# A change to a kernel

A Trainium2 kernel in Tile. Each change is traced through the code before it is run; then its result is given, and at the end why.

## The inputs

From the reference program:

~~~python
D_MODEL = 1024
BATCH = 1
SEQ = 1024
DEPTH = 2
DEC_BATCH = 8
DEC_SEQ = 1
PAST_LEN = 8192
PAGE_SIZE = 128
N_A_LAYERS = (DEPTH + 1) // 2
N_C_LAYERS = DEPTH // 2
A_HEADS = 4
A_DK = 128
A_DV = 128
A_KW = A_HEADS * A_DK
A_WIDTH = A_HEADS * A_DV
A_CHUNK = 32
B_WIDTH = D_MODEL - A_WIDTH
SC_WIDTH = 3
EVEN_SPLITS = (A_KW, 2 * A_KW, 2 * A_KW + A_WIDTH, 2 * A_KW + 2 * A_WIDTH,
               2 * A_KW + 2 * A_WIDTH + B_WIDTH, 2 * A_KW + 2 * A_WIDTH + 2 * B_WIDTH)
IN_EVEN = 2 * A_KW + 2 * A_WIDTH + 3 * B_WIDTH
M_INNER = 2 * D_MODEL
M_HEADDIM = 64
M_HEADS = M_INNER // M_HEADDIM
M_STATE = 128
M_GROUPS = 4
M_HPG = M_HEADS // M_GROUPS
M_CONV = 4
M_CHUNK = 64
M_GN = M_GROUPS * M_STATE
M_CONV_DIM = M_INNER + 2 * M_GN
IN_ODD = M_INNER + M_CONV_DIM + M_HEADS
D_FF = 4 * D_MODEL
EPS = 1e-6
kernel_name = 'hybrid_hgrn2_shortconv_ssd_step'
~~~

The reference program's inputs, by name, type and shape:

~~~text
x_prompt: float32 [1, 1024, 1024]
x_sample: float32 [8, 1, 1024]
c_prompt: float32 [1, 1024]
c_sample: float32 [8, 1024]
state_hgrn: float32 [1, 8, 4, 128, 128]
state_shortconv: float32 [1, 8, 2, 512]
state_ssm: float32 [1, 8, 32, 64, 128]
state_mconv: float32 [1, 8, 3, 3072]
ada_w: float32 [2, 1024, 6144]
ada_b: float32 [2, 6144]
norm_mix: float32 [2, 1024]
norm_mlp: float32 [2, 1024]
norm_final: float32 [1024]
w_in_even: float32 [1, 1024, 3584]
hgrn_lb: float32 [2, 512]
hgrn_gnorm: float32 [1, 128]
sc_w: float32 [1, 3, 512]
w_out_even: float32 [1, 1024, 1024]
w_in_odd: float32 [1, 1024, 5152]
mconv_w: float32 [1, 4, 3072]
mconv_b: float32 [1, 3072]
dt_bias: float32 [1, 32]
a_log: float32 [1, 32]
d_skip: float32 [1, 32]
m_norm: float32 [1, 2048]
w_out_odd: float32 [1, 2048, 1024]
mlp_w1: float32 [2, 1024, 4096]
mlp_w2: float32 [2, 4096, 1024]
~~~

## The kernel

This version passes the check below. Parts that the changes do not touch are left out, as marked.

~~~python
from contextlib import ExitStack
import concourse.bass as bass
import concourse.tile as tile
from concourse import mybir
from concourse._compat import with_exitstack
F32 = mybir.dt.float32
F32R = mybir.dt.float32r
BF16 = mybir.dt.bfloat16
I32 = mybir.dt.int32
AF = mybir.ActivationFunctionType
ALU = mybir.AluOpType
P = 128
D = 1024
KT = 8
T = 1024
NS = 8
TT = T + NS
EPS = 1e-6
NFF = 32
BLK = ((0, 256, 256), (256, 264, 256), (520, 512, 512), (0, 520, 512))
# ... lines 21 to 26 left out
N2, N3E, N3O, N3M = 8, 14, 6, 8
# ... lines 28 to 39 left out
def unit_order():
# ... lines 41 to 45 left out
    for l in range(2):
        if l == 1:
            o += odd_order()
        for c in range(NFF // 4):
            o += [(f"w1{l}", 4 * c + j) for j in range(4)] + [(f"w2{l}", 4 * c + j) for j in range(4)]
# ... lines 51 to 53 left out
    z = lambda i: [("o", 4 * (i % 4) + m) for m in range(4)]
    out = lambda i: [("oo", 4 * (i % 4) + m) for m in range(4)]
    o = [("dt", 0)] + bcx(0)
    for i in range(8):
        if i == 3:
            o += z(3) + out(2) + [("dt", 0)] + bcx(4)
        else:
            o += (bcx(i + 1) if i < 7 else []) + z(i) + (out(i - 1) if i else [])
    return o + out(7)
HX = TT // 2
# ... lines 64 to 73 stand in the diff
    o = []
    units = unit_order()
# ... lines 76 to 82 stand in the diff
class Background:
    def __init__(self):
        self.gens = []
        self.width, self.rate, self.due = 2, 1.0, 0.0
    def add(self, g, first=False):
        self.gens.insert(0 if first else len(self.gens), g)
        return g
    def step(self, g):
        if next(g, self) is self:
            self.gens.remove(g)
    def tick(self, n=1):
        self.due += n * self.rate
        while self.due >= 1.0:
# ... lines 96 to 98 left out
    def drain(self, *which):
        for g in which:
            while g in self.gens:
                self.step(g if self.width == 1 else self.gens[0])
@with_exitstack
def kernel_body(ctx: ExitStack, tc: tile.TileContext, A: dict):
    nc = tc.nc
    V, S, PE = nc.vector, nc.scalar, nc.tensor
    cst = ctx.enter_context(tc.tile_pool(name="cst", bufs=1))
    big = ctx.enter_context(tc.tile_pool(name="big", bufs=1))
    wp = ctx.enter_context(tc.tile_pool(name="wp", bufs=1))
    tp = ctx.enter_context(tc.tile_pool(name="tp", bufs=1))
    dr = ctx.enter_context(tc.tile_pool(name="dr", bufs=1, space=bass.MemoryType.DRAM))
    class Phase:
# ... lines 113 to 125 stand in the diff
    def t3(w=W2, dt=F32):
        t = ph.pool.tile([P, W2], dt, name="t3", tag="t3", bufs=ph.n3)
        return t[:, :w]
    def sm(w):
# ... lines 130 to 151 stand in the diff
    ct = cst.tile([P, KT, 32], F32, name="ct")
    dma(ct, A["cT"])
    dma(cv, A["cvec"])
    dma(cm, A["cmat"])
    def vec(name, i=0, w=1):
        o = _V[name][0]
        return cv[:, o + i:o + i + w]
    ident = cm[:, 0:128]
    cmask = cm[:, 128:256]
    dmask = cm[:, 256:384].bitcast(I32)
# ... lines 162 to 169 left out
    def new_x(dt=F32):
        return big.tile([P, KT, TT], dt, name="x", tag="x")
    x = new_x()
    table = [None]
    def act(out, in_, func, **kw):
        if func in (AF.Exp, AF.Ln):
            if table[0] != "le":
                tc.keep_in_program_order(S.preload_act_table_set("natural_log_exp_and_others"))
                table[0] = "le"
        elif func in (AF.Sigmoid, AF.Silu):
            table[0] = func
# ... lines 181 to 187 stand in the diff
            if todo:
                i, k = todo.pop(0)
                rs = [alloc(512) for _ in range(4)]
                for j, raw in enumerate(rs):
                    dma(raw, A["ada"][i + j][:, k * 512:k * 512 + 512])
                raws.append(rs)
        load()
# ... lines 195 to 205 stand in the diff
            pm = psm()
            for q in range(4):
                PE.transpose(pm[:, q * P:q * P + P], st[:, q * P:q * P + P], ident)
            i0 = 48 * l + 16 * g
            V.tensor_add(mod[:, i0:i0 + 16, :].rearrange("p (j q) b -> p j q b", q=4),
                         pm.rearrange("p (q j b) -> p j q b", q=4, j=4)[:, :, :, 0:9],
                         vec("adab", i0, 16).rearrange("p (j q) -> p j q", q=4).unsqueeze(3)
                         .broadcast_to([P, 4, 4, 9]))
            yield
    ada = [iter(())]
    def ada_steps(n):
        for _ in range(n):
            next(ada[0], None)
    def mi(l, comp):
        return l * 48 + comp * 8
    def make_amod(l, comp, nname, a=None, ks=slice(0, KT)):
        if a is None:
            a = cst.tile([P, KT, 9], F32, name="am", tag="am", bufs=2)
        i, n = mi(l, comp) + ks.start, ks.stop - ks.start
# ... lines 225 to 228 left out
    WIDX = {}
    for u in unit_order():
        if u not in WIDX:
            WIDX[u] = len(WIDX)
    wpos = [0]
    units = []
    limit = [0]
    def load_unit(kind, idx):
        raw = wp.tile([P, 1024], F32, name="raw", tag="raw", bufs=2)
        dma(raw, A["W"][WIDX[(kind, idx)]])
# ... lines 239 to 260 stand in the diff
            r[q] = t3(512)
            V.tensor_add(r[q], *((a11, a21) if q == 7 else (a12, s2)))
        return r.pop(q)
    def prep(kind, idx):
        pool, sfx, n = wp, "", 3
        if ph.extra_w:
            ph.nw += 1
            if ph.nw % (3 + ph.extra_w) < ph.extra_w:
                pool, sfx, n = ph.pool, "x", ph.extra_w
        if (kind[:2], idx) == ("w2", NFF - 1):
            t = big.tile([P, 4160], F32R, name="wx", tag="hB", bufs=2)
            hi, lo = t[:, 0:1024], t[:, 1024:2048]
            raw = load_unit(kind, idx)
            S.copy(hi, raw)
            V.tensor_sub(lo, raw, hi.bitcast(F32))
            return hi, lo
# ... lines 277 to 284 stand in the diff
            return hi, lo
        raw = load_unit(kind, idx)
        S.copy(hi, raw)
        V.tensor_sub(lo, raw, hi.bitcast(F32))
        return hi, lo
    def need(kind, idx):
# ... lines 291 to 297 stand in the diff
        return u
    def mm3(pt, trip, first=True, last=True):
        n = len(trip)
        for i, (wh, wl, xh, xl) in enumerate(trip):
            PE.matmul(pt, wh, xh, start=first and i == 0, stop=False)
            PE.matmul(pt, wh, xl, start=False, stop=False)
            PE.matmul(pt, wl, xh, start=False, stop=last and i == n - 1)
    def new_h(hf, tag=None):
        n = HALF_N[hf]
        tag = tag or ("hA", "hB")[hf]
        hh = big.tile([P, KT, n], F32R, name="hh", tag=tag, bufs=2, padded_shape=[P, KT, 520])
        hl = big.tile([P, KT, n], F32R, name="hl", tag=tag, bufs=2, padded_shape=[P, KT, 520])
# ... lines 310 to 315 left out
    def h_trip(unit, b, ks=range(KT)):
        hi, lo = unit
        return [(hi[:, k * P:k * P + P], lo[:, k * P:k * P + P]) + hsl(k, b) for k in ks]
    def gemm_h(unit, b):
        pt = pg()[:, :BLK[b][1]]
        mm3(pt, h_trip(unit, b))
        return pt
    def rms(sq, n):
        out = []
        for o, w in ((0, n),) if n <= 512 else ((0, 256), (256, n - 256)):
            pt = psm()
            PE.matmul(pt[:, :w], ones, sq[:, o:o + w], start=True, stop=True)
            out.append((o, w, pt))
        return out
    def newton(pts, n, cnt, l=None):
        l = t2(n) if l is None else l
        v = t2(n)
# ... lines 333 to 336 left out
        q = t2(n)
        S.activation(q, l, AF.Square)
        V.tensor_mul(q, q, v)
        V.scalar_tensor_tensor(l, q, 3.0, l, op0=ALU.subtract, op1=ALU.mult)
        return l
    class Norm:
        def __init__(self, b):
            self.b, self.acc, self.prev = b, None, None
        def add(self, m):
            s, n, _ = BLK[self.b]
            if self.acc is None:
                self.acc = t2(n)
                S.activation(self.acc, x[:, m, s:s + n], AF.Square)
            else:
                q = t2(n)
                S.activation(q, x[:, m, s:s + n], AF.Square)
                V.tensor_add(self.acc, self.acc, q)
        def rstd(self, r=None):
            s, n, _ = BLK[self.b]
            return newton(rms(self.acc, n), n, D, r)
        def finish(self, am, shi):
            for _ in self.finish_gen(am, shi):
                pass
        def finish_gen(self, am, shi, r=None):
            s, n, npr = BLK[self.b]
            if r is None:
# ... lines 363 to 365 left out
            for k in range(KT):
                q = t2(npr)
                V.scalar_tensor_tensor(q, x[:, k, s:s + npr], am[:, k, 0:1], r[:, :npr], op0=ALU.mult, op1=ALU.mult)
                hs = hh[:, k, o:o + npr]
                S.activation(hs, q, AF.Identity, bias=mod[:, shi + k, 0:1])
                V.scalar_tensor_tensor(hl[:, k, o:o + npr], q, mod[:, shi + k, 0:1], hs.bitcast(F32),
# ... lines 372 to 374 left out
            if npr < n:
                q = sm(64).rearrange("p (k b) -> p k b", b=NS)
                V.tensor_mul(q, x[:, :, 512:520], r[:, npr:n].unsqueeze(1).broadcast_to([P, KT, NS]))
                V.tensor_mul(q, q, am[:, :, 1:9])
                V.tensor_add(q, q, mod[:, shi:shi + 8, 1:9])
                hs = hh[:, :, o + npr:o + n]
                S.copy(hs, q)
                V.tensor_sub(hl[:, :, o + npr:o + n], q, hs.bitcast(F32))
    class Resid:
        def __init__(self, gi):
            self.gi = gi
            self.acc = tp.tile([P, KT, NS], F32, name="racc", tag="racc", bufs=2)
            V.memset(self.acc, 0.0)
        def add(self, m, b, pt):
            s, n, npr = BLK[b]
            V.scalar_tensor_tensor(x[:, m, s:s + npr], pt[:, :npr], mod[:, self.gi + m, 0:1], x[:, m, s:s + npr],
                                   op0=ALU.mult, op1=ALU.add)
            if npr < n:
                V.tensor_add(self.acc[:, m, :], pt[:, npr:n], self.acc[:, m, :])
        def fin_sample(self, m):
            V.tensor_mul(self.acc[:, m, :], self.acc[:, m, :], mod[:, self.gi + m, 1:9])
            V.tensor_add(x[:, m, 512:520], x[:, m, 512:520], self.acc[:, m, :])
    def out_tile(ws, srcs, res, m, b):
        n = BLK[b][1]
        pt = pg()
        mm3(pt[:, :n], [w + s(b) for w, s in zip(ws, srcs)])
        res.add(m, b, pt[:, :n])
    def out_seq(ws, srcs, res):
        seq = [(m, b) for m in range(KT) for b in range(3)]
        seq[:6] = [(0, 0), (0, 1), (1, 0), (1, 1), (0, 2), (1, 2)]
        for i, (m, b) in enumerate(seq):
            out_tile(ws(m), srcs, res, m, b)
            if i % 2:
                bg.tick()
    def late(nm, gen):
        for m in range(KT):
# ... lines 411 to 416 stand in the diff
            nm = Norm(g) if last(g) else None
            for m in range(KT):
                for b in GRP[g]:
                    out_tile(ws(m), srcs, res, m, b)
                if 1 in GRP[g]:
                    res.fin_sample(m)
                if nm and g not in lazy:
                    nm.add(m)
                if g != 0 or m == 1:
                    bg.tick()
            if nm:
                gen = last(g)(nm)
                hgen[g] = bg.add(late(nm, gen) if g in lazy else gen)
    def rows(units):
        return lambda m: [(hi[:, m * P:m * P + P], lo[:, m * P:m * P + P]) for hi, lo in units]
# ... lines 432 to 434 left out
    FW = 1040
    def new_ff():
        return (ph.pool.tile([P, FW], F32R, name="ffh", tag="ffh", bufs=ph.nff),
                ph.pool.tile([P, FW], F32R, name="ffl", tag="ffl", bufs=ph.nff))
    def ff_src(ff):
        return lambda b: (ff[0][:, BLK[b][0]:BLK[b][0] + BLK[b][1]], ff[1][:, BLK[b][0]:BLK[b][0] + BLK[b][1]])
    def split_to(hi, lo, src):
        S.copy(hi, src)
        V.tensor_sub(lo, src, hi.bitcast(F32))
    M = {}
    xd = dr.tile([P, KT, TT], F32, name="xd")
    def spill(b):
        s, n, _ = BLK[b]
        for k in range(0, KT, 2):
            dma_aux(xd[:, k:k + 2, s:s + n], x[:, k:k + 2, s:s + n])
    def mlp_norm(nm, am, shi, r=None):
        b = nm.b
        s, n, npr = BLK[b]
        if b == 3:
            M["B1"] = [big.tile([P, KT, HX], F32R, name="hh", tag="hA", bufs=2, padded_shape=[P, KT, 520])
                       for _ in range(2)]
        if r is None:
            r = nm.rstd()
            yield
        if npr < n:
            q = x[:, :, 512:520]
            V.tensor_mul(q, q, r[:, npr:n].unsqueeze(1).broadcast_to([P, KT, NS]))
            V.tensor_mul(q, q, am[:, :, 1:9])
            V.tensor_add(q, q, mod[:, shi:shi + 8, 1:9])
        for k in range(KT):
# ... lines 465 to 467 left out
            if b == 3:
                split_to(M["B1"][0][:, k], M["B1"][1][:, k], x[:, k, 0:HX])
            if k % 2:
                yield
    def mlp_sums():
        hs = lambda k, i: x[:, k, i * HX:i * HX + HX]
        Q = [big.tile([P, KT, HX], F32R, name="hh", tag="hB", bufs=2, padded_shape=[P, KT, 520]) for _ in range(2)]
        R = [ph.pool.tile([P, KT, HX], F32R, name="hr", tag="hr", bufs=2, padded_shape=[P, KT, 520]) for _ in range(2)]
        B1 = M["B1"]
        M["Q"], M["R"] = Q, R
        M[1] = [(B1[0][:, k], B1[1][:, k]) for k in range(4)]
        M[2] = [(B1[0][:, 4 + k], B1[1][:, 4 + k]) for k in range(4)]
        M[3] = [(Q[0][:, k], Q[1][:, k]) for k in range(4)]
        M[7] = [(Q[0][:, 4 + k], Q[1][:, 4 + k]) for k in range(4)]
        M[5] = [(R[0][:, k], R[1][:, k]) for k in range(4)]
        M[6] = [(R[0][:, 4 + k], R[1][:, 4 + k]) for k in range(4)]
        yield
        h2 = lambda k, i: x[:, k:k + 2, i * HX:i * HX + HX]
        o2 = lambda t, k: (t[0][:, k:k + 2], t[1][:, k:k + 2])
        for k in (0, 2):
            V.tensor_sub(h2(k, 1), h2(4 + k, 1), h2(k, 1))
            V.tensor_add(h2(k, 0), h2(k, 0), h2(k, 1))
            split_to(*o2(R, 4 + k), h2(k, 0))
            yield
# ... lines 492 to 497 stand in the diff
            split_to(*o2(R, k), h2(4 + k, 1))
            yield
        ts = [t2(HX) for _ in range(4)]
        for k in range(4):
            V.tensor_sub(ts[k], hs(k, 0), hs(4 + k, 0))
        yield
        X = M["X"] = new_x(F32R)
        M[4] = [(X[:, k, 0:HX], X[:, k, HX:TT]) for k in range(4)]
        for k in range(4):
# ... lines 507 to 513 stand in the diff
        v2 = lambda a: a.rearrange("p (a t) -> p a t", a=2)
        saved, keep, U = {}, {}, {}
        stage = [0]
        def ff_out(m, half, src, sign):
            r = src
            S.activation(r, r, AF.Relu, scale=sign)
            S.activation(r, r, AF.Square)
            if stage[0] is None:
                hi, lo = t2(HX, F32R), t2(HX, F32R)
                split_to(hi, lo, r)
                for i, a in enumerate((hi, lo)):
                    dma_aux(fd[m][:, i, half * HX:half * HX + HX], a)
            else:
                k = 4 + stage[0] % 4
                stage[0] += 1
                hi, lo = (M["X"][:, k, i * HX:i * HX + HX] for i in range(2))
                split_to(hi, lo, r)
                dma_aux(fd[m][:, :, half * HX:half * HX + HX], v2(M["X"][:, k]))
        def product(w, q, pt):
            o, (hi, lo) = w
            for hb in range(2):
                c = slice(hb * HX // 2, (hb + 1) * HX // 2)
                mm3(pt[:, hb, 0:HX // 2], [(hi[:, o + k * P:o + k * P + P], lo[:, o + k * P:o + k * P + P],
                                            M[q][k][0][:, c], M[q][k][1][:, c]) for k in range(4)])
        def load_ff(c):
# ... lines 539 to 556 stand in the diff
                sums = bg.add(mlp_sums())
# ... lines 558 to 614 stand in the diff
                    ws = quads({j: need(f"w2{l}", 4 * c + j)})
                    for m in (2 * j, 2 * j + 1):
                        for b in range(3):
                            out_tile(ws(m), srcs, res, m, b)
                            bg.tick()
            else:
                out_last(quads([need(f"w2{l}", 4 * c + j) for j in range(4)]), srcs, res, lorder, last)
    lbt = cst.tile([P, 4], F32, name="lbt")
    lbo = cst.tile([P, 4], F32, name="lbo")
    def hgrn_consts():
# ... lines 625 to 642 left out
    def hgrn_gen(h, hf, st, carry, ff):
# ... lines 644 to 646 left out
        f = st.pop("f")
        V.tensor_scalar(f, f, lbo[:, h:h + 1], lbt[:, h:h + 1], op0=ALU.mult, op1=ALU.add)
        k = t3(n)
# ... lines 650 to 656 left out
        V.tensor_tensor_scan(B, scanm, B, 0.0, op0=ALU.mult, op1=ALU.add)
# ... lines 658 to 665 left out
        o = t3(n)
        dm = o[:, :512]
        V.tensor_sub(v8(dm), B8, B8[:, :, 31:32].broadcast_to([P, 8, 64]))
        kd = t3(512)
        act(kd, dm, AF.Exp, scale=-1.0)
        ge = t3(512)
# ... lines 672 to 674 left out
        xx = t3(512)
# ... lines 676 to 680 left out
        q = st.pop("q")
        q4 = v4(q[:, :512])
        if hf == 0:
            qs = sm(8)
            V.tensor_copy(qs, q[:, 512:520])
# ... lines 686 to 691 left out
        at = k[:, :512]
# ... lines 693 to 695 left out
        pa = psm()
# ... lines 697 to 700 left out
        px = psm()
        for sb in range(4):
            PE.matmul(px[0:64, sb * 64:sb * 64 + 64], x4[:, sb, 0:64], x4[:, sb, 64:P], start=True, stop=True)
        S.copy(at4[0:64, :, 64:P], px[0:64, 0:256].rearrange("p (a t) -> p a t", t=64))
        yield
        while "v" not in st:
            yield
        vt = st.pop("v")
        pt = psm()
        for sb in range(4):
            PE.transpose(pt[:, sb * P:sb * P + P], vt[:, sb * P:sb * P + P], ident)
        if hf == 0:
            vd = dr.tile([NS, P], F32, name="vd", tag="vd", bufs=2)
            dma(vd.rearrange("b p -> p b"), vt[:, 512:520])
        vn = vt[:, :512]
        S.copy(vn, pt)
        pt = psm()
# ... lines 718 to 720 left out
        S.copy(kn, pt)
        yield
        pd = psm()
        for sb in range(4):
            PE.matmul(pd[:, sb * P:sb * P + P], kn[:, sb * P:sb * P + P], vn[:, sb * P:sb * P + P],
                      start=True, stop=True)
        Ss = []
        Sh = t3(512)
        yield
        for sb in range(4):
            Ss.append(carry.get("S"))
            Sn = Sh[:, sb * P:sb * P + P]
            if Ss[-1] is None:
                V.tensor_copy(Sn, pd[:, 0:P])
            else:
                V.scalar_tensor_tensor(Sn, Ss[-1], dec[:, sb:sb + 1], pd[:, sb * P:sb * P + P],
# ... lines 737 to 740 left out
        if hf == 0:
            vb = [t2(512), t2(512)]
# ... lines 743 to 745 left out
        po = psm()
        for sb in range(4):
            c = slice(sb * P, sb * P + P)
            PE.matmul(po[:, c], vn[:, c], at[:, c], start=True, stop=Ss[sb] is None)
            if Ss[sb] is not None:
                PE.matmul(po[:, c], Ss[sb], B[:, c], start=False, stop=True)
        S.copy(o[:, :512], po)
        yield
        if hf == 0:
            stts = []
            for qq in range(2):
                stt = t2(512)
# ... lines 758 to 764 left out
                stts.append(stt)
                yield
            pq = psm()
            for b in range(NS):
                PE.matmul(pq[:, b:b + 1], stts[b // 4][:, (b % 4) * P:(b % 4) * P + P], qs[:, b:b + 1],
# ... lines 770 to 772 left out
            S.copy(o[:, 512:520], pq[:, 0:8])
        while "g" not in st:
            yield
        g = st.pop("g")
        t0 = 520 * hf
        sq = t2(n)
# ... lines 779 to 784 left out
        V.scalar_tensor_tensor(r, r, gnh, g, op0=ALU.mult, op1=ALU.mult)
        yield
        split_to(ff[0][:, t0:t0 + n], ff[1][:, t0:t0 + n], r)
    def head(h, ff):
        carry = {}
        gens = []
        for hf in range(2):
            st = {}
            if hf and h == 0:
                bg.drain(hgen.pop(2))
            def evac(name, func):
                st["new" + name] = t3(HALF_N[hf])
                def ev(b, o, n, pt):
                    d = st["new" + name][:, o:o + n]
                    if func is None:
                        S.copy(d, pt)
# ... lines 801 to 804 left out
                    if b != 0:
                        st[name] = st.pop("new" + name)
                return ev
            def run(name, kind_idx, func):
                u = need(*kind_idx)
                unit_gemm(u, HALF_BLKS[hf], evac(name, func))
            if h == 0 and hf == 0:
                us = [need("e", h), need("e", 4 + h)]
                evs = [evac("q", None), evac("f", AF.Sigmoid)]
                pts = [(i, b, pg()[:, :BLK[b][1]]) for i in range(2) for b in range(2)]
                for ks in (range(4), range(4, KT)):
# ... lines 816 to 823 left out
            gens.append(bg.add(hgrn_gen(h, hf, st, carry, ff)))
# ... lines 825 to 827 left out
    def conv_uv(j):
        cgs = [t3(HALF_N[hf]) for hf in range(2)]
        w = lambda tap: vec("scw", tap * 4 + j)
        def ev_c(b, o, n, pt):
            S.copy(cgs[HALF[b]][:, o:o + n], pt)
        unit_gemm(need("e", 20 + j), (0, 1, 2), ev_c)
        us, outs = {}, []
        def ev_h(b, o, n, pt):
            hf = HALF[b]
            if hf not in us:
                us[hf] = t3(HALF_N[hf] + 2)
# ... lines 839 to 858 left out
            outs.append(c)
        unit_gemm(need("e", 24 + j), (0, 1, 2), ev_h)
# ... lines 861 to 868 left out
    def even_mixer(res, last):
# ... lines 870 to 877 left out
        bg.drain(*g01)
        out_seq(rows([need("eo", 0), need("eo", 1)]), [ff_src(f) for f in fa], res)
# ... lines 880 to 882 left out
        bg.drain(*g23)
        out_seq(rows([need("eo", 2), need("eo", 3)]), [ff_src(f) for f in fb], res)
        fa = [new_ff(), new_ff()]
        unit_gemm(need("e", 16), (0, 1, 2), conv_gate(c0, fa[0]))
        unit_gemm(need("e", 17), (0, 1, 2), conv_gate(c1, fa[1]))
        c0 = conv_uv(2)
        c1 = conv_uv(3)
        out_seq(rows([need("eo", 4), need("eo", 5)]), [ff_src(f) for f in fa], res)
        fa = [new_ff(), new_ff()]
        u0, u1 = need("e", 18), need("e", 19)
# ... lines 893 to 895 left out
        bg.width = 1
        out_last(rows([need("eo", 6), need("eo", 7)]), [ff_src(f) for f in fa], res, (3, 2), last, (2,))
# ... lines 898 to 903 left out
    def dtile(w=136):
        t = ph.pool.tile([P, 136], F32, name="dtr", tag="dtr", bufs=4)
        return t[:, :w]
    def odd_dt(hf, o):
        u = need("dt", 0)
        nt = 128 if hf else 136
        raw = dtile(nt)
        hs3 = ph.pool.tile([P, 4, P], F32, name="hs3", tag="hs3", bufs=2)
        def ev(b, oo, n, pt):
            r0 = OFF[b] // P
            for rr in range(BLK[b][2] // P):
                r = r0 + rr
                S.activation(raw[32 * r:32 * r + 32, 0:P], pt[32 * r:32 * r + 32, rr * P:rr * P + P], AF.Identity,
                             bias=vec("dtb")[32 * r:32 * r + 32])
            if b == 1:
                S.activation(raw[:, P:nt], pt[:, 256:264], AF.Identity, bias=vec("dtb"))
        unit_gemm(u, HALF_BLKS[hf], ev)
        e, q, z = dtile(nt), dtile(nt), dtile(nt)
        S.activation(e, raw, AF.Abs)
        act(e, e, AF.Exp, scale=-1.0)
        V.tensor_scalar(q, e, 2.0, None, op0=ALU.add)
# ... lines 925 to 930 left out
        V.scalar_tensor_tensor(q, q, 1.0, z, op0=ALU.add, op1=ALU.mult)
        V.tensor_scalar(q, q, 2.0, None, op0=ALU.mult)
        dtt = z
        V.scalar_tensor_tensor(dtt, raw, 0.0, q, op0=ALU.max, op1=ALU.add)
        da = e
        V.tensor_scalar(da, dtt, na, None, op0=ALU.mult)
        cs = raw
        V.tensor_tensor_scan(cs[:, 0:P], ones, da[:, 0:P], 0.0, op0=ALU.mult, op1=ALU.add)
        csd = dr.tile([P, P], F32, name="csd", tag="csd", bufs=2)
# ... lines 940 to 942 left out
        esd = dr.tile([P, P], F32, name="esd", tag="esd", bufs=2)
        dma(esd, ecs)
        cdd = dr.tile([P, 1], F32, name="cdd", tag="cdd", bufs=2)
# ... lines 946 to 951 left out
        if hf == 0:
# ... lines 953 to 957 left out
            o.dts = ph.pool.tile([P, 2, 16, NS], F32, name="dts")
# ... lines 959 to 962 left out
        def rest():
            yield
            yield
            pt = psm()
# ... lines 967 to 971 left out
        return bg.add(rest())
    def odd_conv(hf, t, unit, dst):
        n = HALF_N[hf]
        raw = t3(n + 3)
# ... lines 976 to 978 left out
        if hf == 0:
            V.memset(raw[:, 0:3], 0.0)
        else:
            V.tensor_copy(raw[:, 0:3], halo[:, t, :])
        def ev(b, o, nb, pt):
            S.copy(raw[:, 3 + o:3 + o + nb], pt)
# ... lines 985 to 987 left out
            for tap in (2, 1, 0):
                V.scalar_tensor_tensor(acc[:, 0:512], raw[:, tap:tap + 512], w(tap), acc[:, 0:512],
# ... lines 990 to 994 left out
        V.tensor_copy(halo[:, t, :], raw[:, 512:515])
        if hf == 0:
            V.tensor_copy(mxs[:, t, :], raw[:, 515:523])
    def odd_bcx(hf, g, o, before):
# ... lines 999 to 1002 left out
        for i in range(6):
            if i == 2:
                before()
            odd_conv(hf, ts[i], need("o", 16 + ts[i]), dst[i])
            silus.append(dst[i])
# ... lines 1008 to 1012 left out
    def odd_ssd(hf, g, o):
# ... lines 1014 to 1020 left out
        def load(r):
            hs = 32 * r + 8 * g
            Rs = []
            for q in range(2):
                R = t2(512)
                dma(R, o.csd[hs + 4 * q:hs + 4 * q + 4].rearrange("(o h) t -> o (h t)", o=1).broadcast_to([P, 512]))
                Rs.append(R)
            return Rs
        def load_e(r):
            hs = 32 * r + 8 * g
            if hf == 0 and r == 0:
                return None
            E = t2(512)
            for hh in range(2):
                ev = o.esd[hs:hs + 8].rearrange("(m h) t -> h m t", h=2)[hh:hh + 1]
# ... lines 1036 to 1038 left out
        pb = psm()
        for r in range(4):
            PE.transpose(pb[:, r * P:r * P + P], Bt[:, r * P:r * P + P], ident)
        Bn = t3(512)
        S.copy(Bn, pb)
        pc = psm()
# ... lines 1045 to 1047 left out
        cb = t3(512)
        V.tensor_mul(a4(cb), a4(pc), cmask.unsqueeze(1).broadcast_to([P, 4, P]))
        Rs = load(0)
        yield
        for r in range(4):
            c = slice(r * P, r * P + P)
            hs = 32 * r + 8 * g
            first = hf == 0 and r == 0
            nat8 = lambda i: o.nat[:, i, hs:hs + 8].unsqueeze(2).broadcast_to([P, 8, 64])
            px = psm()
            for m in range(4):
                PE.transpose(px[:, m * P:m * P + P], xt[m][:, c], ident)
            for q, R in enumerate(Rs):
                for hh in range(4):
                    S.activation(R[:, hh * P:hh * P + P], R[:, hh * P:hh * P + P], AF.Relu,
                                 bias=o.nat[:, 1, hs + 4 * q + hh:hs + 4 * q + hh + 1], scale=-1.0)
                act(R, R, AF.Exp, scale=-1.0)
            xd = t2(512)
            V.tensor_mul(v8(xd), v8(px), nat8(0))
            xw = t2(512)
            V.tensor_mul(v8(xw), v8(xd), nat8(2))
            for R in Rs:
                V.tensor_mul(a4(R), a4(R), cb[:, c].unsqueeze(1).broadcast_to([P, 4, P]))
# ... lines 1071 to 1073 left out
            yd = psm()
# ... lines 1075 to 1079 left out
            if not first:
                yo = psm()
                for m in range(4):
                    PE.matmul(yo[:, m * P:m * P + P], St[:, m * P:m * P + P], Ct[:, c], start=True, stop=True)
            dS = psm()
            PE.matmul(dS, Bn[:, c], xw, start=True, stop=True)
            if r < 3:
                Rs = load(r + 1)
# ... lines 1088 to 1091 left out
            else:
                V.tensor_mul(v8(St), v8(St), o.cd[:, hs:hs + 8].unsqueeze(2).broadcast_to([P, 8, 64]))
# ... lines 1094 to 1102 left out
    def alternate(*gs):
        gs = list(gs)
        while gs:
            for g in list(gs):
                if next(g, None_) is None_:
# ... lines 1108 to 1111 left out
    def odd_sample(g, o):
        par = 4 * (g % 2)
        ds = []
        for i in range(2):
            d = dr.tile([NS, P], F32, name="bcd", tag="bcd", bufs=4)
            dma(d.rearrange("b p -> p b"), o.bcz[:, par + i, 512:520])
            ds.append(d)
        yield
        yield
        dx = tp.tile([P, 4, 16], F32, name="dx", tag="dx", bufs=2)
        for q in range(2):
            bc = []
            for i in range(2):
                t = t3(512)
                dma(t, ds[i][4 * q:4 * q + 4].rearrange("(o b) p -> o (b p)", o=1).broadcast_to([P, 512]))
                bc.append(t)
            for m in range(4):
# ... lines 1129 to 1132 left out
                stt = t2(512)
# ... lines 1134 to 1147 left out
    def odd_z(hf, g, o):
        par = 4 * (g % 2)
        n = HALF_N[hf]
        for m in range(4):
            z = o.bcz[:, (2, 3, 6, 7)[m], 0:n]
            def ev(b, oo, nb, pt):
                S.copy(z[:, oo:oo + nb], pt)
            unit_gemm(need("o", 4 * g + m), HALF_BLKS[hf], ev)
            silus.append(z)
    def odd_norm(hf, g, o, srcs, spare=False):
# ... lines 1158 to 1160 left out
        for m in range(4):
            y = o.xy[:, par + m, 0:n]
            V.tensor_mul(y, y, o.bcz[:, (2, 3, 6, 7)[m], 0:n])
            q = t2(n)
            S.activation(q, y, AF.Square)
            if acc is None:
# ... lines 1167 to 1175 left out
        if spare:
            fs = [(t3(512, F32R), t2(512, F32R)) for _ in range(4)]
# ... lines 1178 to 1180 left out
        for m in range(4):
# ... lines 1182 to 1188 left out
            def src(b, f=f, f0=f0):
# ... lines 1190 to 1192 left out
            srcs.append(src)
            if m == 1:
                yield
    def odd_mixer(res, norm_half, last):
        nonlocal halo, mst, mxs
        halo = ph.pool.tile([P, 24, 3], F32, name="halo")
        mst = ph.pool.tile([P, 3, 24, NS], F32, name="mst")
        mxs = ph.pool.tile([P, 24, NS], F32, name="mxs")
# ... lines 1201 to 1206 left out
        Sp = ph.pool.tile([P, 4, 512], F32, name="ssd_state")
        o.S = [Sp[:, g] for g in range(4)]
        o.xy = big.tile([P, 8, 520], F32, name="xy", tag="hB", bufs=2)
        o.bcz = big.tile([P, 8, 520], F32, name="bcz", tag="hB", bufs=2)
        oh = [o, Odd()]
        oh[1].__dict__.update(o.__dict__)
        srcs = [[] for _ in range(8)]
        ssd, ng = [None] * 8, [None] * 8
        def bcx(i):
            if i >= 2:
                bg.drain(ssd[i - 2])
            if i % 4 == 0:
                dt = odd_dt(i // 4, oh[i // 4])
            def before():
                if i >= 2:
                    norm(i - 2)
                    bg.drain(ng[i - 2])
            odd_bcx(i // 4, i % 4, oh[i // 4], before)
            if i % 4 == 0:
                bg.drain(dt)
# ... lines 1227 to 1232 left out
        def norm(i, spare=False):
            if ng[i] is None:
                bg.drain(ssd[i])
# ... lines 1236 to 1239 left out
        def out(i):
            bg.drain(ng[i])
            hf, blks = i // 4, HALF_BLKS[i // 4]
            nm = Norm(2) if i == 7 else None
            for j in range(4):
                ws = quads({j: need("oo", 4 * (i % 4) + j)})
                for m in (2 * j, 2 * j + 1):
                    for b in blks:
                        out_tile(ws(m), srcs[i], res, m, b)
                    if m == FLUSH:
                        flush_silus()
                    if i == 3:
                        res.fin_sample(m)
# ... lines 1253 to 1255 left out
            if nm:
                bg.drain(*bg.gens)
                last(nm)
        bg.width, bg.rate = 1, RATE_A
        bg.add(norm_half[0][0]())
        bcx(0)
        for i in range(8):
            if i == 3:
# ... lines 1264 to 1266 left out
                bg.drain(hb)
# ... lines 1268 to 1283 left out
        out(7)
        bg.width, bg.rate = 1, 1.0
        dma(A["o_mcp"], halo)
        dma(A["o_mcs"][:, 0:2], mst[:, 1:3])
        dma(A["o_mcs"][:, 2], mxs)
    def upto(name):
        ends = {"even": [k for k, u in enumerate(order) if u[0] == "eo"][-1] + 1,
                "mlp0": [k for k, u in enumerate(order) if u[0] == "w20"][-1] + 1,
                "odd": [k for k, u in enumerate(order) if u[0] == "oo"][-1] + 1, "mlp1": len(order)}
        limit[0] = ends[name]
# ... lines 1294 to 1299 stand in the diff
            for q in range(2):
                dma(x[:, 4 * q:4 * q + 4, c], A["xT"][:, 4 * q:4 * q + 4, c])
        ada[0] = ada_gen(0, t3)
        load_x(3)
        nm = Norm(3)
        for m in range(KT):
            nm.add(m)
        r = nm.rstd()
        H[0], H[1] = new_h(0), new_h(1)
        ada_steps(KT + 2)
        am = make_amod(0, 1, "nmix")
        for _ in nm.finish_gen(am, mi(0, 0), r):
            pass
        def second():
            load_x(2)
            nm = Norm(2)
            for m in range(KT):
# ... lines 1317 to 1319 left out
            yield from nm.finish_gen(am, mi(0, 0))
        hgen[2] = bg.add(second())
        def to_mlp0(b):
            def gen(nm):
                if b == 3:
                    state["am"] = make_amod(0, 4, "nmlp")
                spill(b)
                yield from mlp_norm(nm, state["am"], mi(0, 3))
            return gen
        even_mixer(Resid(mi(0, 2)), to_mlp0)
        ada_steps(99)
    def to_odd(b):
        def gen(nm):
            state["am1"] = make_amod(1, 1, "nmix")
            H[0] = new_h(0)
# ... lines 1335 to 1343 stand in the diff
        r = []
        def sums():
            if state.get(amod) is None:
                state[amod] = make_amod(1, 4, "nmlp")
            nm = Norm(b)
            for m in range(KT):
                nm.add(m)
                if m % 2:
                    yield
            r.append(nm)
            r.append(nm.rstd(ph.pool.tile([P, W2], F32, name="rh", tag="rh", bufs=1)[:, :BLK[b][1]]))
        def finish():
            if comp:
                spill(b)
                yield
                yield from mlp_norm(r[0], state[amod], mi(1, comp), r[1])
            else:
                H[hf] = new_h(hf, tag)
                yield from r[0].finish_gen(state[amod], mi(1, comp), r[1])
        return sums, finish
    def to_mlp1(nm):
        spill(2)
# ... lines 1366 to 1371 stand in the diff
    nf = cst.tile([P, KT], F32, name="nf")
    V.tensor_scalar(nf, vec("nfin", 0, 8), -0.5, None, op0=ALU.mult)
    def to_out(nm):
        s, n, _ = BLK[nm.b]
        r = nm.rstd()
        yield
        for m in range(KT):
            y = x[:, m, s:s + n]
            V.scalar_tensor_tensor(y, y, nf[:, m:m + 1], r, op0=ALU.mult, op1=ALU.mult)
            if m % 2:
# ... lines 1382 to 1390 stand in the diff
def pack(inputs):
    import numpy as np
    I = {k: np.asarray(v) for k, v in inputs.items()}
    f = np.ascontiguousarray
    out = {}
    xt = np.concatenate([I["x_prompt"][0, :512], I["x_sample"][:, 0], I["x_prompt"][0, 512:]], axis=0).T
    out["xT"] = f(xt.reshape(KT, P, TT).transpose(1, 0, 2))
    ct = np.zeros((D, 32), np.float32)
    ct[:, 0:1] = I["c_prompt"].T
    ct[:, 1:9] = I["c_sample"].T
    out["cT"] = f(ct.reshape(KT, P, 32).transpose(1, 0, 2))
    aw = I["ada_w"]
    out["ada"] = f(aw.reshape(2, KT, P, 12, 512).transpose(0, 3, 2, 1, 4).reshape(24, P, KT * 512))
# ... lines 1404 to 1422 left out
    col = lambda w, m: w[:, m * P:m * P + P].reshape(KT, P, P).transpose(1, 0, 2).reshape(P, 1024)
# ... lines 1424 to 1431 left out
    for n, (kind, idx) in enumerate(seen):
        W[n] = get[kind](idx)
# ... lines 1434 to 1453 left out
def kernel(**inputs):
# ... lines 1455 to 1461 left out
    for name, a in arrays.items():
        aps[name] = nc.dram_tensor(name, a.shape, _mybir.dt.from_np(a.dtype), kind="ExternalInput").ap()
    for name, shape in _OUTS.items():
        aps[name] = nc.dram_tensor(name, shape, _mybir.dt.float32, kind="ExternalOutput").ap()
# ... lines 1466 to 1469 left out
~~~

## The check

Each version is built for the chip and then run in the instruction-level simulator with its race detector on. The run must end, and the outputs must be finite and agree with the reference within bounds. A version can fail by a data race, a semaphore race, a deadlock, NaN or inf, wrong values, a read of memory that it has not written, or a refusal by the build. The simulator fills memory that was never written with NaN and refuses most reads of bytes that still belong to an earlier tile. Tile gives a tile its slot at its first write; tiles of one tag take their slots in the order in which the code first writes them, while other ready work may be reordered; a deadlock over slots is found when the kernel is built. The race detector takes semaphore waits and drains, with what follows from them, as order. Queue order serves between TensorE's matmuls and transposes, except in the row-tile case below; on another engine it does not order a compute instruction's write after an earlier compute instruction's read, whatever the distance. It also counts as data races, when nothing orders them, two engines on one PSUM bank and 32-partition quadrant, reads included; two matmuls from different row tiles of one tiling mode into one bank and quadrant; and two Pool instructions in which different Q7 cores both read or both write the same 16 partitions, the cores being counted from each operand's start partition. A wait on an engine's compute instruction covers its earlier compute instructions. Most reads of SBUF or PSUM bytes last written under another tensor's name are refused, padding included.

## Change 1, to the kernel above

~~~diff
--- before.py
+++ after.py
@@ -64,10 +64,15 @@
 NPAIR = NFF // 2
 LEAD, TAIL = 8, 2
 PROD = (1, 6, 7, 5, 2, 4, 3)
-SPLIT = set(range(LEAD)) | set(range(NPAIR - TAIL, NPAIR))
-FRONT = [[(p, q) for p in r for q in (1, 2)] for r in (range(LEAD), range(NPAIR - TAIL, NPAIR))]
-BACK = lambda r: [(p, q) for p in r for q in PROD if p not in SPLIT or q not in (1, 2)]
-AOPS = FRONT[0] + BACK(range(NPAIR - TAIL - 1)) + FRONT[1] + BACK(range(NPAIR - TAIL - 1, NPAIR))
+ENDS = range(LEAD), range(NPAIR - TAIL, NPAIR)
+SPLIT = {p for r in ENDS for p in r}
+FRONT = [[(p, q) for p in r for q in (1, 2)] for r in ENDS]
+BACK = lambda r, qs=PROD: [(p, q) for p in r for q in qs if p not in SPLIT or q not in (1, 2)]
+AREST = (BACK(range(2, NPAIR - TAIL - 1)) + FRONT[1] + BACK(range(NPAIR - TAIL - 1, NPAIR - 1))
+         + BACK((NPAIR - 1,), (6, 7, 4, 5, 3)))
+AOPS = FRONT[0] + BACK((0, 1), (6, 7)) + BACK((0, 1), (5, 4, 3)) + AREST
+APREP = (FRONT[0] + BACK((0,), (6, 7, 4, 3)) + BACK((1,), (6, 7)) + BACK((0, 1), (5,)) + BACK((1,), (4, 3)) + AREST)
+APOS = {o: i for i, o in enumerate(APREP)}
 def pair_tiles(p):
     return 8 * (p // 4) + p % 4, 8 * (p // 4) + p % 4 + 4
 def work_order():
@@ -76,7 +81,7 @@
     for l in range(2):
         first = units.index((f"w1{l}", 0))
         o += units[:first] if l == 0 else odd_order()
-        o += [(f"a{l}", j) for j in range(len(AOPS) // 2)]
+        o += [(f"a{l}", j) for j in range(len(APREP) // 2)]
         for c in range(NFF // 4):
             o += [(f"w2{l}", 4 * c + j) for j in ((2, 3, 0, 1) if c == 0 else range(4))]
     return o
@@ -113,13 +118,13 @@
         pool = ps = None
         n3 = 0
         extra_w = 0
-        pairs = None
     ph = Phase()
-    def phase(ectx, name, n3=0, extra_w=0, nff=2, pairs=False):
+    def phase(ectx, name, n3=0, extra_w=0, nff=2):
         ph.pool = ectx.enter_context(tc.tile_pool(name=name, bufs=1))
+        ph.n3, ph.extra_w, ph.nw, ph.nff = n3, extra_w, 0, nff
+    def psum(ectx, name, npg=4, npsm=4, npd=0):
         ph.ps = ectx.enter_context(tc.tile_pool(name="ps" + name, bufs=1, space=bass.MemoryType.PSUM))
-        ph.n3, ph.extra_w, ph.nw, ph.nff = n3, extra_w, 0, nff
-        ph.pairs = [] if pairs else None
+        ph.npg, ph.npsm, ph.npd = npg, npsm, npd
     def t2(w=W2, dt=F32):
         t = tp.tile([P, W2], dt, name="t2", tag="t2", bufs=N2)
         return t[:, :w]
@@ -130,22 +135,17 @@
         t = tp.tile([P, 64], F32, name="sm", tag="sm", bufs=6)
         return t[:, :w]
     def pd():
-        return ph.ps.tile([P, 2, 512], F32, name="pd", tag="pd", bufs=4)
+        return ph.ps.tile([P, 2, 512], F32, name="pd", tag="pd", bufs=ph.npd)
     def pg():
-        if ph.pairs is None:
-            return ph.ps.tile([P, 512], F32, name="pg", tag="pg", bufs=4)
-        if not ph.pairs:
-            t = pd()
-            ph.pairs += [t[:, 0], t[:, 1]]
-        return ph.pairs.pop(0)
+        return ph.ps.tile([P, 512], F32, name="pg", tag="pg", bufs=ph.npg)
     def psm():
-        if ph.pairs is not None:
-            return pd()[:, 0]
-        return ph.ps.tile([P, 512], F32, name="psm", tag="psm", bufs=4)
+        if not ph.npsm:
+            return ph.ps.tile([P, 2, 512], F32, name="pm", tag="pd", bufs=ph.npd)[:, 0]
+        return ph.ps.tile([P, 512], F32, name="psm", tag="psm", bufs=ph.npsm)
     def dma(out, in_):
         nc.sync.dma_start(out=out, in_=in_)
     def dma_aux(out, in_):
-        nc.gpsimd.dma_start(out=out, in_=in_)
+        tc.keep_in_program_order(nc.gpsimd.dma_start(out=out, in_=in_))
     bg = Background()
     cv = cst.tile([P, NV], F32, name="cv")
     cm = cst.tile([P, NCM], F32, name="cm")
@@ -181,7 +181,7 @@
         S.activation(out, in_, func, **kw)
     mod = cst.tile([P, 96, 9], F32, name="mod")
     act(ct, ct, AF.Silu)
-    def ada_gen(l, alloc):
+    def ada_gen(l, alloc, rest=None):
         todo = [(12 * l + 4 * g, k) for g in range(3) for k in range(KT)]
         raws = []
         def load():
@@ -195,11 +195,14 @@
         yield
         for g in range(3):
             pt = psm()
+            if not raws:
+                load()
             for k in range(KT):
                 for j, raw in enumerate(raws.pop(0)):
                     PE.matmul(pt[32 * j:32 * j + 32], ct[:, k], raw, start=k == 0, stop=k == KT - 1,
                               tile_position=(0, 32 * j))
-                load()
+                if (g, k) != (rest, KT - 1):
+                    load()
                 yield
             st = alloc(512)
             S.copy(st, pt)
@@ -239,22 +242,20 @@
         return raw
     asrc = {}
     def operand(l, p, q):
-        lead = p in SPLIT and q in (1, 2)
-        key = (l, p, lead)
+        key = (l, p)
         m1, m2 = pair_tiles(p)
         if key not in asrc:
             r = asrc[key] = {}
             w = load_unit(f"w1{l}", m1)
             a11, a12 = w[:, 0:512], w[:, 512:1024]
             r[1], r[2] = a11, a12
-            if not lead:
-                w = load_unit(f"w1{l}", m2)
-                a21, a22 = w[:, 0:512], w[:, 512:1024]
-                r[4] = a22
-                r[5], r[6] = t3(512), t3(512)
-                V.tensor_add(r[5], a21, a22)
-                V.tensor_add(r[6], r[5], a11)
-                r["a"] = a11, a12, a21, r[6]
+            w = load_unit(f"w1{l}", m2)
+            a21, a22 = w[:, 0:512], w[:, 512:1024]
+            r[4] = a22
+            r[5], r[6] = t3(512), t3(512)
+            V.tensor_add(r[5], a21, a22)
+            V.tensor_add(r[6], r[5], a11)
+            r["a"] = a11, a12, a21, r[6]
         r = asrc[key]
         if q in (7, 3):
             a11, a12, a21, s2 = r["a"]
@@ -277,8 +278,14 @@
         hi = pool.tile([P, 1024], F32R, name="whi", tag="whi" + sfx, bufs=n)
         lo = pool.tile([P, 1024], F32R, name="wlo", tag="wlo" + sfx, bufs=n)
         if kind[0] == "a":
+            l, ops = int(kind[1]), APREP[2 * idx:2 * idx + 2]
+            if ops in ([(p, 1), (p, 2)] for p in SPLIT):
+                raw = load_unit(f"w1{l}", pair_tiles(ops[0][0])[0])
+                S.copy(hi, raw)
+                V.tensor_sub(lo, raw, hi.bitcast(F32))
+                return hi, lo
             for i in range(2):
-                src = operand(int(kind[1]), *AOPS[2 * idx + i])
+                src = operand(l, *ops[i])
                 c = slice(512 * i, 512 * i + 512)
                 S.copy(hi[:, c], src)
                 V.tensor_sub(lo[:, c], src, hi[:, c].bitcast(F32))
@@ -291,7 +298,8 @@
         i = wpos[0]
         assert order[i] == (kind, idx), (i, order[i], kind, idx)
         wpos[0] += 1
-        ada_steps(1)
+        if kind[0] != "a":
+            ada_steps(1)
         while len(units) <= min(i + AHEAD, max(i, limit[0] - 1)):
             units.append(prep(*order[len(units)]))
         u, units[i] = units[i], None
@@ -411,6 +419,8 @@
             nm.add(m)
             if m % 2:
                 yield
+        for _ in range(4):
+            yield
         yield from gen
     def out_last(ws, srcs, res, grps, last, lazy=()):
         for g in grps:
@@ -492,6 +502,11 @@
         for k in (0, 2):
             split_to(*o2(Q, 4 + k), h2(k, 1))
             yield
+    def mlp_more_sums():
+        hs = lambda k, i: x[:, k, i * HX:i * HX + HX]
+        h2 = lambda k, i: x[:, k:k + 2, i * HX:i * HX + HX]
+        o2 = lambda t, k: (t[0][:, k:k + 2], t[1][:, k:k + 2])
+        Q, R = M["Q"], M["R"]
         for k in (0, 2):
             split_to(*o2(Q, k), h2(4 + k, 1))
             V.tensor_sub(h2(4 + k, 1), h2(k, 0), h2(4 + k, 1))
@@ -507,7 +522,7 @@
             split_to(*M[4][k], ts[k])
             if k % 2:
                 yield
-    def mlp(l, res, last, lorder=(3, 2), more=iter(())):
+    def mlp(l, ctx_b, res, last, lorder=(3, 2)):
         nonlocal x
         bg.width = 1
         fd = [dr.tile([P, 2, TT], F32R, name="fd", tag=f"fd{i}") for i in range(NFF)]
@@ -539,18 +554,23 @@
             pool, tag = ((big, "hA"), (ph.pool, "hr"), (big, "hB"), (ph.pool, "hr"), (big, "hB"), (ph.pool, "hr"),
                          (big, "hA"), (ph.pool, "hr"))[c]
             ffs = [pool.tile([P, 4, FW], F32R, name="ffc", tag=tag, bufs=2) for _ in range(2)]
+            yield ffs
             for j in range(4):
                 for i in range(2):
                     dma_aux(ffs[i][:, j, 0:TT], fd[4 * c + j][:, i])
-            return ffs
+                    yield
         def kept(p):
             if p in SPLIT and p not in saved:
                 saved[p] = t3(HX)
                 dma_aux(saved[p], keep[p])
-        cur = None
+        e = ctx.enter_context(ExitStack())
+        psum(e, f"a{l}", 0, 0, 4)
+        ada_steps(3)
+        got, ffs = [], None
         for i, (p, q) in enumerate(AOPS):
-            if i % 2 == 0:
-                cur = need(f"a{l}", i // 2)
+            n = APOS[p, q]
+            while len(got) <= n // 2:
+                got.append(need(f"a{l}", len(got)))
             if i == 0:
                 stage[0] = None
                 bg.drain(hgen.pop(3, None))
@@ -558,57 +578,66 @@
                 bg.step(sums)
             elif i == 2 * LEAD:
                 bg.drain(hgen.pop(2), sums)
+                sums = bg.add(mlp_more_sums())
+            elif i == 2 * LEAD + 4:
+                bg.drain(sums)
                 stage[0] = 0
             elif p == NPAIR - 1 and q not in (1, 2):
                 stage[0] = None
             if q == 6:
                 kept(p)
-            elif q == 7 and p + 1 < NPAIR:
+            elif q == 4 and p + 1 in keep:
                 kept(p + 1)
-            w = (512 * (i % 2), cur)
+            w = 512 * (n % 2), got[n // 2]
             m1, m2 = pair_tiles(p)
             pt = pd()
             product(w, q, pt)
             pv = pt[:, :, 0:HX // 2]
             if q == 1:
-                U[1] = t2(HX)
-                S.copy(v2(U[1]), pv)
+                U[p, 1] = t2(HX)
+                S.copy(v2(U[p, 1]), pv)
                 if p in SPLIT:
                     keep[p] = dr.tile([P, HX], F32, name="kept", tag=f"kept{p}")
-                    dma_aux(keep[p], U[1])
+                    dma_aux(keep[p], U[p, 1])
             elif q == 6:
-                U[1], U[2] = saved.pop(p, U[1]), t2(HX)
-                V.tensor_sub(v2(U[2]), v2(U[1]), pv)
+                U[p, 1], U[p, 2] = saved.pop(p, U[p, 1]), t2(HX)
+                V.tensor_sub(v2(U[p, 2]), v2(U[p, 1]), pv)
             elif q == 7:
-                U[3] = t2(HX)
-                V.tensor_add(v2(U[3]), pv, v2(U[2]))
+                U[p, 3] = t2(HX)
+                V.tensor_add(v2(U[p, 3]), pv, v2(U[p, 2]))
             elif q == 5:
                 c = t2(HX)
-                V.tensor_add(v2(c), pv, v2(U[3]))
-                V.tensor_add(v2(U[2]), pv, v2(U[2]))
+                V.tensor_add(v2(c), pv, v2(U[p, 3]))
+                V.tensor_add(v2(U[p, 2]), pv, v2(U[p, 2]))
                 ff_out(m2, 1, c, -1.0)
             elif q == 2:
-                c = t2(HX) if p in SPLIT else U[1]
-                V.tensor_add(v2(c), pv, v2(U[1]))
+                c = t2(HX) if p in SPLIT else U[p, 1]
+                V.tensor_add(v2(c), pv, v2(U[p, 1]))
                 ff_out(m1, 0, c, 1.0)
             elif q == 4:
-                V.tensor_add(v2(U[3]), pv, v2(U[3]))
-                ff_out(m2, 0, U[3], -1.0)
+                V.tensor_add(v2(U[p, 3]), pv, v2(U[p, 3]))
+                ff_out(m2, 0, U[p, 3], -1.0)
                 if p == NPAIR - 1:
                     x = new_x()
                     for k in (4, 5, 6, 7, 0, 1, 2, 3):
                         dma_aux(x[:, k], xd[:, k])
             else:
-                V.tensor_add(v2(U[2]), pv, v2(U[2]))
-                ff_out(m1, 1, U[2], 1.0)
+                V.tensor_add(v2(U[p, 2]), pv, v2(U[p, 2]))
+                ff_out(m1, 1, U[p, 2], 1.0)
             if (p, q) == FRONT[1][-1]:
-                ffs = load_ff(0)
+                ff0 = load_ff(0)
+                ffs = next(ff0)
+            elif ffs:
+                next(ff0, None)
             bg.tick(2)
-        ada[0] = more
+            if i < 2 * LEAD:
+                ada_steps(1)
+        e.close()
+        psum(ctx_b, f"b{l}", 6, 2)
         NCH = NFF // 4
         for c in range(NCH):
             if c:
-                ffs = load_ff(c)
+                ffs, *_ = load_ff(c)
             srcs = [ff_src((ffs[0][:, j], ffs[1][:, j])) for j in range(4)]
             if c < NCH - 1:
                 for j in (2, 3, 0, 1) if c == 0 else range(4):
@@ -1294,6 +1323,7 @@
     state = {}
     with ExitStack() as e:
         phase(e, "even", n3=N3E)
+        psum(e, "even")
         upto("even")
         def load_x(g):
             c = slice(BLK[g][0], BLK[g][0] + BLK[g][1])
@@ -1335,9 +1365,10 @@
             yield from nm.finish_gen(state["am1"], mi(1, 0))
         return gen if b == 3 else None
     with ExitStack() as e:
-        phase(e, "mlp0", n3=N3M, pairs=True)
+        phase(e, "mlp0", n3=N3M)
         upto("mlp0")
-        mlp(0, Resid(mi(0, 5)), to_odd, more=ada_gen(1, t2))
+        ada[0] = ada_gen(1, lambda w: t2(w) if ph.npg else t3(w), 1)
+        mlp(0, e, Resid(mi(0, 5)), to_odd)
         ada_steps(99)
         bg.drain(*bg.gens)
     def half_norm(b, hf, tag, amod, comp):
@@ -1366,6 +1397,7 @@
         hgen[2] = bg.add(mlp_norm(nm, state["am2"], mi(1, 3)))
     with ExitStack() as e:
         phase(e, "odd", n3=N3O)
+        psum(e, "odd")
         upto("odd")
         odd_mixer(Resid(mi(1, 2)), (half_norm(2, 1, "hA", "am1", 0), half_norm(3, 0, "hA", "am2", 3)),
                   to_mlp1)
@@ -1382,9 +1414,9 @@
                 dma(A["o_y"][m - 1:m + 1, :, s:s + n].rearrange("m p t -> p m t"), x[:, m - 1:m + 1, s:s + n])
                 yield
     with ExitStack() as e:
-        phase(e, "mlp1", n3=N3M, pairs=True)
+        phase(e, "mlp1", n3=N3M)
         upto("mlp1")
-        mlp(1, Resid(mi(1, 5)), lambda b: to_out, (2, 1, 0))
+        mlp(1, e, Resid(mi(1, 5)), lambda b: to_out, (2, 1, 0))
         bg.drain(*bg.gens)
 _OUTS = {"o_y": (KT, P, TT), "o_hgp": (4, P, P), "o_hgs": (4, P, NS * P), "o_scp": (P, 4, 2), "o_scs": (P, 4, NS, 2),
          "o_ssp": (4, P, 512), "o_sss": (16, P, NS * P), "o_mcp": (P, 24, 3), "o_mcs": (P, 3, 24, NS)}
~~~

### Trace

1. The diff in order.
- Constants: AREST, AOPS (run order), APREP (preparation order) and APOS. Pair 15 now runs 6, 7, 4, 5, 3.
- Phase, `psum`, `pg`, `psm`: PSUM pools split from the phases. Tag `pd` is 4 x 2 banks in the first MLP half; `pg`/`psm` are 6 + 2 in the second.
- `dma_aux` is kept in program order.
- `ada_gen`: `rest`, and a reload when `raws` is empty.
- `operand`: key (l, p) without `lead`; always two `raw` tiles and two `t3`.
- `prep`: a shortcut for units [(p,1),(p,2)].
- `need`: no ada step for "a" units.
- `late`: four more yields. `mlp_sums` is cut in two.
- `mlp`: PSUM pool swap, `got`/APOS lookup, `U[p, q]`, generator `load_ff`.
- Callers pass `e`.

2. PSUM space. Even and odd phases: 4 + 4 = 8 banks. First MLP half: 4 x 2 = 8. Second half: 6 + 2 = 8, after `e.close()`. That matches the 8 banks per partition the Trainium skill states, so space closes.

3. Does `ada_gen` straddle the PSUM swap with an open accumulation? One `load()` precedes the first yield, so steps run 1, then 9 per group (8 of k, 1 for the tail). Groups 0 and 1 end at step 19. The loop gives `ada_steps(3)` plus 16 for `i < 2 * LEAD`, which is 19. The load at (1, 7) is skipped by `if (g, k) != (rest, KT - 1)`, and group 2 begins with `if not raws: load()`. "a" units no longer step it. The count closes exactly.

4. APREP positions. NPAIR = 16, LEAD = 8, TAIL = 2, SPLIT = {0..7, 14, 15}.
- FRONT[0]: 16 ops, positions 0 to 15.
- Pairs 0 and 1: 4 + 2 + 2 + 2 = 10, to position 25.
- `BACK(range(2, NPAIR - TAIL - 1))` is p = 2..12: six split pairs of 5 = 30, five full pairs of 7 = 35, together 65, positions 26 to 90.
- FRONT[1]: positions 91 to 94: (14,1), (14,2), (15,1), (15,2).
- Pair 13: 95 to 101. Pair 14 (6, 7, 5, 4, 3): 102 to 106. Pair 15: 107 to 111. Total 112, so 56 units.

5. Does the shortcut in `prep` catch the tail? It tests `ops in ([(p, 1), (p, 2)] for p in SPLIT)` with `ops = APREP[2 * idx:2 * idx + 2]`. Units 0 to 7 match: the front starts at 0. At the tail, unit 45 is [(12,3), (14,1)], unit 46 is [(14,2), (15,1)], unit 47 is [(15,2), (13,1)]. None matches, since 91 is odd. All three go through `operand`. Before the change the same odd position was served by the separate `lead` key, which loaded only m1 and kept nothing for later.

6. What `operand` now keeps. At (14,1) it loads two `raw` tiles, A (a11, a12) and B (a21, a22), and stores `r["a"] = a11, a12, a21, r[6]` and `r[4] = a22`. Later readers under the same key: (14,7) reads a11 and a21, (14,4) copies a22, (14,3) reads a12. So A and B live until positions 103 to 106. `raw` has `bufs=2`.

7. Next in preparation order is (15,1) in unit 46: key (l, 15) is new, so `load_unit` first-writes C and D. Both slots belong to A and B. C can start only when A or B is released, that is after the adds for (14,7) and either (14,3) for A or (14,4) for B.

8. Can those later readers run ahead and free the slots? Both tiles need the (14,7) add, written into `r[q] = t3(512)`. That `t3` is first written after pair 15's `r[5], r[6] = t3(512), t3(512)`, and tiles of one tag get their first writes in code order. `V.tensor_add(r[5], a21, a22)` of pair 15 needs the second tile D. So (14,7) waits for pair 15's r[5], which waits for D, which waits for A or B, which wait for (14,7). That is a closed cycle. A larger `t3` count would not open it, since the order is by first write.

9. A second chain agrees. `whi` has 3 slots (`extra_w` 0). Unit 46's second half is a copy from C, and unit 47 needs C as well. (14,4) is position 105, unit 52, whose `whi` first write follows 46 to 51, while 46 and 47 can never be finished and released. Pair 13's raws also come after C and D. No alternative order exists on the printed lines.

10. Is the head free of the same hold? Units 0 to 7 take the shortcut, with transient raws. Pair 0's preparation 6, 7, 4, 3 ends its raw use before pair 1 loads; (0,5) reads only `r[5]`, a `t3`. Pair 1's (4, 3) come before pair 2. Raws never exceed two there. For `whi`, unit 9 waits through (0,3) and unit 11 through (1,5), while unit 10 frees after (1,7) for unit 12; three slots suffice.

11. `t2` at the head: U[0,2], U[0,3], U[1,2], U[1,3] and four `ts` make 8 = N2. The `ts` tiles drain before (0,5) through `split_to(*M[4][k], ts[k])`, which needs only the old `x` released. No cycle shows.

12. `kept(1)` is called again at (0,4), after `saved.pop` at (1,6). It writes a `t3` nobody reads; harmless.

13. Pair 15's run order 6, 7, 4, 5, 3: q == 4 adds into `U[p, 3]`, and `ff_out` applies Relu and Square in place (`r = src`). Then q == 5 computes `V.tensor_add(v2(c), pv, v2(U[p, 3]))` from the clobbered tile. Formerly 5 preceded 4. This gives wrong m2, half 1 values for hidden pair 15: a certain value fault if the kernel ever ran.

14. Ranking. The slot cycle of steps 7 and 8 is independent of timing and is met while the kernel is being built, ahead of any numbers. The wrong values of step 13 would come only afterwards. The forecast is a deadlock over the `raw` slots at the preparation of (15,1).

Verdict before the run: it deadlocks (chance of passing: 3 in 100).

### Result

The version deadlocked.

~~~text
DeadlockException: Deadlock detected!
Tile racc_21366 (needed by I-21367, InstMemset from kernel.py::395) is waiting for a slot of tag 'racc' (without tag= or offset=, a tile's tag is its name) of pool 'tp' (bufs=2); all of that tag's slots are held by racc_12561, racc_5046.
Tile raw_8438 (needed by I-8439, InstDMACopy from kernel.py::146) is waiting for a slot of tag 'raw' (without tag= or offset=, a tile's tag is its name) of pool 'wp' (bufs=2); all of that tag's slots are held by raw_8370, raw_8372.
If the tiles on a line above must be live at the same time, raise bufs= for their tag or give some of them another tag.
  line 1498, in kernel: with _tile.TileContext(nc) as tc:
~~~

## Trying a fix

Steps 7 and 8 found it: raw_8438 is likely pair 15's first tile; raw_8370 and raw_8372, pair 14's, hold both `raw` slots. The racc line follows. Restoring the separate lead key frees transient fronts at odd positions. Step 13's clobbered `U[p, 3]` needs its own tile.

~~~diff
--- before.py
+++ after.py
@@ -243,5 +243,5 @@
     asrc = {}
     def operand(l, p, q):
-        key = (l, p)
+        key = (l, p, p in SPLIT and q in (1, 2))
         m1, m2 = pair_tiles(p)
         if key not in asrc:
@@ -250,4 +250,6 @@
             a11, a12 = w[:, 0:512], w[:, 512:1024]
             r[1], r[2] = a11, a12
+            if key[2]:
+                return r.pop(q)
             w = load_unit(f"w1{l}", m2)
             a21, a22 = w[:, 0:512], w[:, 512:1024]
@@ -616,6 +618,7 @@
                 ff_out(m1, 0, c, 1.0)
             elif q == 4:
-                V.tensor_add(v2(U[p, 3]), pv, v2(U[p, 3]))
-                ff_out(m2, 0, U[p, 3], -1.0)
+                c = t2(HX) if p == NPAIR - 1 else U[p, 3]
+                V.tensor_add(v2(c), pv, v2(U[p, 3]))
+                ff_out(m2, 0, c, -1.0)
                 if p == NPAIR - 1:
                     x = new_x()
~~~

Units 45 to 47 now take one `raw` tile each for pairs 14 and 15 and no `t3`, as in the passing version, and pair 13 loads after both are copied. Pair 15 keeps its order 6, 7, 4, 5, 3 with one more `t2`; U2, U3, c, hi, lo stay within eight. What remains is a fault in the PSUM swap or the new preparation order that the deadlock hid. Chance of passing: 80 in 100.

The patched version passed the check.

The run confirms the cure under the simulator, without a run on a chip; the repair of `operand` and the repair at `q == 4` were not run apart. It gives up part of the change: the separate lead key returns, so m1 of pairs 14 and 15 is loaded twice. "pair 13 loads after both are copied" is too strong: its first tile needs only one free slot. The unread second `kept(1)` of step 12 stays in the patched version; it is part of neither fault.

## Why change 1 failed

The deciding rule is Tile's: tiles of one tag are first written in code order, so the add for (14,7) cannot take its `t3` before pair 15's `r[5]`, which needs `raw` tiles whose two slots pair 14 holds until after that add. Before the change `FRONT[1]` also started at the odd position 91, but the `lead` key loaded only m1 and kept nothing past (p, 2). The second fault, read from the code, is that `q == 4` rewrites pair 15's `U[p, 3]` in place before `q == 5` reads its old value.

On a chip. The build stops while the instructions are being ordered, so no program exists and nothing reaches a chip.

The trace in hindsight. Steps 5 to 8 decided it: the odd start at 91, the two retained `raw` tiles and the `t3` order. The message confirms the tag, `bufs=2` and two holders. Positions 91 to 94 and 102 to 111, the total of 112 and the 19 ada steps hold on recount. Step 5 overstates one point: the `lead` key did keep `a12` for (p, 2), which for pairs 14 and 15 falls in the next unit.

Step 13's second fault is real in the printed code. The deadlock came first, so it was not run. In the patched version `t2(HX)` takes the result when p is `NPAIR - 1`. Its run finds no deadlock at the head, in line with steps 10 and 11. The trace did not foresee the `racc` line, likely a later `Resid` stalled behind the stuck work.

To carry over. When a fast path matches whole pairs cut from an operation list, count whether each group starts at an even position. If not, follow what the fallback keeps live against the tag's `bufs` and the order of first writes.
